# A change to a kernel

A Trainium2 kernel in Tile. Each change is traced through the code before it is run; then its result is given, and at the end why.

## The inputs

From the reference program:

~~~python
D_MODEL = 2048
BATCH = 1
SEQ = 512
DEPTH = 1
HEAD_DIM = 128
N_HEADS_A = 8
N_HEADS_B = 8
D_A = N_HEADS_A * HEAD_DIM
D_B = N_HEADS_B * HEAD_DIM
D_MIX = D_A + D_B
Q_RANK = 512
IDX_HEADS = 16
IDX_DIM = 64
TOPK_MAX = 256
N_BUCKETS = 32
MAX_DISTANCE = 128
Q_BLOCK = 128
N_GROUPS = 4
EXPERTS_PER_GROUP = 8
N_EXPERTS = N_GROUPS * EXPERTS_PER_GROUP
EXPERT_TOPK = 2
D_EXPERT = 512
MOE_BLOCK = 128
N_MOD = 6
EPS = 1e-6
IN_COLS = (Q_RANK, HEAD_DIM, HEAD_DIM, IDX_DIM, IDX_HEADS, D_B, D_B, D_B)
D_IN = sum(IN_COLS)
kernel_name = "hymba_dsa_stickbreak_hmoe_layer"
_drawn_inputs = setup_inputs
def setup_inputs(seed: int = 0) -> dict:
    key = jax.random.key(seed)
    ks = jax.random.split(key, 24)
    f = jnp.float32
    nrm = lambda k, shape, s: jax.random.normal(k, shape, f) * s
    L, D = DEPTH, D_MODEL
    return {
        "x": nrm(ks[0], (BATCH, SEQ, D), 1.0),
        "c": nrm(ks[1], (BATCH, D), 1.0),
        "w_mod": nrm(ks[2], (L, D, N_MOD * D), 0.5 * D ** -0.5),
        "b_mod": nrm(ks[3], (L, N_MOD * D), 0.02),
        "ln1_g": 1.0 + nrm(ks[4], (L, D), 0.02),
        "w_in": nrm(ks[5], (L, D, D_IN), D ** -0.5),
        "q_norm_g": 1.0 + nrm(ks[6], (L, Q_RANK), 0.02),
        "w_q_up": nrm(ks[7], (L, Q_RANK, D_A + IDX_HEADS * IDX_DIM), Q_RANK ** -0.5),
        "q_gain": 1.0 + nrm(ks[8], (L, HEAD_DIM), 0.02),
        "k_gain": 1.0 + nrm(ks[9], (L, HEAD_DIM), 0.02),
        "rel_bias": nrm(ks[10], (N_BUCKETS, N_HEADS_A), 0.5),
        "gn_a": 1.0 + nrm(ks[11], (L, D_A), 0.02),
        "gn_b": 1.0 + nrm(ks[12], (L, D_B), 0.02),
        "w_out": nrm(ks[13], (L, D_MIX, D), D_MIX ** -0.5),
        "ln2_g": 1.0 + nrm(ks[14], (L, D), 0.02),
        "router_g": nrm(ks[15], (L, D, N_GROUPS), D ** -0.5),
        "router_e": nrm(ks[16], (L, D, N_EXPERTS), D ** -0.5),
        "w_gate": nrm(ks[17], (L, N_EXPERTS, D, D_EXPERT), D ** -0.5),
        "w_up": nrm(ks[18], (L, N_EXPERTS, D, D_EXPERT), D ** -0.5),
        "w_down": nrm(ks[19], (L, N_EXPERTS, D_EXPERT, D), D_EXPERT ** -0.5),
    }
def setup_inputs(seed=0):
    import zlib
    import numpy as np
    out = dict(_drawn_inputs(seed))
    spreads = {}
    factors = {'ln1_g': 4.006,
     'q_norm_g': 4.74,
     'q_gain': 8.0,
     'k_gain': 8.0,
     'gn_a': 8.0,
     'gn_b': 7.873,
     'ln2_g': 4.507}
    for name, (base, spread) in spreads.items():
        noise = np.random.default_rng([zlib.crc32(name.encode()), seed]).standard_normal(out[name].shape)
        drawn = base * np.exp(spread * noise) if base else spread * noise
        out[name] = __import__('jax').numpy.asarray(drawn.astype(out[name].dtype))
    for name, factor in factors.items():
        out[name] = (out[name] * factor).astype(out[name].dtype)
    return out
~~~

## The kernel

This version passes the check below. Parts that the changes do not touch are left out, as marked.

~~~python
import math
from contextlib import ExitStack
import numpy as np
import concourse.bass as bass
import concourse.tile as tile
from concourse import mybir
from concourse.bass import ds
from concourse._compat import with_exitstack
F32 = mybir.dt.float32
F32R = mybir.dt.float32r
BF = mybir.dt.bfloat16
I32 = mybir.dt.int32
AF = mybir.ActivationFunctionType
OP = mybir.AluOpType
AX = mybir.AxisListType
PSUM = bass.MemoryType.PSUM
P = 128
S = 512
D = 2048
HD = 128
NA = 848
NE = 32
EPS = 1e-6
NEG = -1e30
SEL = -3e38
CAP = 64
V_SC1, V_SH1, V_SC2, V_SH2, V_LN1, V_LN2, V_C = (16 * i for i in range(7))
V_QN, V_QG, V_KG, V_GA, V_GB = 112, 116, 117, 118, 126
NV = 134
C_ID, C_US, C_CM, C_SK, C_EI, C_D8, C_D4, C_K, C_T = 0, 128, 256, 384, 400, 432, 440, 444, 508
NC_ = 516
AWAY = 4096
ORDER = ("B0", "B4", "Q2", "Q3", "Q0", "Q1", "B1", "B3", "B5")
SEGS = ("B0 B4 Q2 Q3", "Q0 Q1 B1", "B3", "B5", "O0 O1", "O2 O3 O4 O5")
MODS = (20, 2, 6, 12, 4, 17)
RATES = (1.2, 1.4, 1.1, 1.5, 0.6, 0.95, 0.2, 0.8, 0.65)
ROOM = (3, 3, 4)
PRE = 3
FAR = ("B0",)
class Lanes:
    def __init__(self, n):
        self.q, self.owed, self.k = [[] for _ in range(n)], 0.0, 0
    def add(self, lane, *gs):
        self.q[lane] += gs
    def tick(self, n=1.0):
        self.owed += n * len(self.q)
        while self.owed >= 1:
            self.owed -= 1
            q = self.q[self.k]
            self.k = (self.k + 1) % len(self.q)
            if q and next(q[0], StopIteration) is StopIteration:
                q.pop(0)
    def until(self, cond):
        while not cond():
            self.tick()
    def drain(self):
        self.until(lambda: not any(self.q))
@with_exitstack
def tile_hybrid_layer(ctx: ExitStack, tc, A, out, dbg=None):
    nc = tc.nc
    xT, w_mod, rel_bias = (A[k] for k in ("xT", "w_mod", "rel_bias"))
    w_gate, w_up, w_down = A["w_gate"], A["w_up"], A["w_down"]
    sm = ctx.enter_context(tc.tile_pool(name="sm", bufs=1))
    big = ctx.enter_context(tc.tile_pool(name="big", bufs=23))
    ps = ctx.enter_context(tc.tile_pool(name="ps", bufs=4, space=PSUM))
    ctx.enter_context(tc.manual_schedule())
    def slot(shape, dt=F32, name="b"):
        t = big.tile(shape, dt, name=name, tag="b")
        return t
    def bank(tag, name, dt=F32):
        t = ps.tile([P, 512], dt, name=name, tag=tag)
        return t
    V, G, T, SC, Q = nc.vector, nc.gpsimd, nc.tensor, nc.scalar, nc.sync
    def act(o, i, f=AF.Copy, **kw):
        return SC.activation(o, i, f, **kw)
    def mm(o, l, r, start, stop, skip=False):
        return T.matmul(o, l, r, start=start, stop=stop, skip_group_check=skip)
    def debug(name, ap):
        if dbg is not None and name in dbg:
            G.dma_start(dbg[name], ap)
    def k2(shape, name, dt=F32):
        t = sm.tile(shape, dt, name=name, tag="k2", bufs=4)
        return t
    vecs = sm.tile([P, NV], F32, name="vecs")
    cst = sm.tile([P, NC_], F32, name="cst")
    ohd = k2([32, 384], "ohd")
    relb = sm.tile([32, 8], F32, name="relb")
    Q.dma_start(vecs, A["vecs"])
    xt = []
    def load_x(c):
        t = slot([P, 4, S], name=f"xt{c}")
        for e in range(2):
            Q.dma_start(t[:, 2 * e:2 * e + 2], xT.rearrange("(c e p j) t -> c e p j t", c=4, e=2, j=2)[c, e])
        xt.append(t)
    G.dma_start(cst, A["cst"])
    G.dma_start(ohd, A["ohd"])
    G.dma_start(relb, rel_bias)
    ident = cst[:, C_ID:C_ID + 128]
    one1 = sm.tile([P, 1], F32, name="one1")
    V.memset(one1, 1.0)
    mone1 = sm.tile([P, 1], F32, name="mone1")
    V.memset(mone1, -1.0)
    ones, mones = (t.to_broadcast([P, P]) for t in (one1, mone1))
    eps = sm.tile([P, 1], F32, name="eps")
    V.memset(eps, EPS)
    negU = sm.tile([P, P], F32, name="negU")
    cmask = cst[:, C_CM:C_CM + 128]
    ustrict = cst[:, C_US:C_US + 128]
    identb = sm.tile([P, P], BF, name="identb")
    smaskb = sm.tile([P, P], BF, name="smaskb")
    nc.scalar.preload_act_table_set("natural_log_exp_and_others")
    sil = sm.tile([P, 16], F32, name="sil")
    act(sil, vecs[:, V_C:V_C + 16], AF.Exp, scale=-1.0)
    V.tensor_scalar(sil, sil, 1.0, None, op0=OP.add)
    V.reciprocal(sil, sil)
    V.tensor_tensor(sil, sil, vecs[:, V_C:V_C + 16], op=OP.mult)
    def rstd(o, i, n):
        act(o, i, AF.Ln, scale=1.0 / n, bias=eps)
        act(o, o, AF.Exp, scale=-0.5)
        t = sm.tile(list(o.shape), F32, name="rt", tag="tmp", bufs=3)
        V.scalar_tensor_tensor(t, i, n * EPS, o, op0=OP.add, op1=OP.mult)
        V.scalar_tensor_tensor(t, t, 1.0 / n, o, op0=OP.mult, op1=OP.mult)
        V.tensor_scalar(t, t, -0.5, 1.5, op0=OP.mult, op1=OP.add)
        V.tensor_tensor(o, o, t, op=OP.mult)
    w_mod_v = w_mod.rearrange("(p i) n -> p i n", i=16)
    w_g_v = w_gate.rearrange("e (c p j) f -> e c p j f", c=4, j=4)
    w_u_v = w_up.rearrange("e (c p j) f -> e c p j f", c=4, j=4)
    w_d_v = w_down.rearrange("e (j p) d -> e j p d", p=P)
    w_dc_v = w_down.rearrange("e (j p) d -> e p j d", p=P)
    SH1, SC1, G1, SH2, SC2, G2 = range(6)
    def src(it):
        k = it[0]
        if k == "m":
            _, v, c, q = it
            if c is None:
                return w_mod_v[:, q, v * D:v * D + D], [P, D]
            o, n, r = PIECES[c]
            return A["w_m1"][c, v, q].rearrange("p (r n) -> p r n", r=r), [P, r, n]
        if k == "A":
            _, c, h = it
            return A["w_a"][c, h].rearrange("p (j n) -> p j n", j=2), [P, 2, NA]
        if k == "B":
            _, n, c = it
            return A["w_b"][n, c].rearrange("e p (j n) -> p e j n", j=2), [P, 2, 2, 512]
        if k == "Q":
            return A["w_q"][it[1]].rearrange("p (j n) -> p j n", j=4), [P, 4, 512]
        if k == "O":
            _, c, q = it
            return A["w_o"][c, q].rearrange("p (j n) -> p j n", j=4), [P, 4, 512]
        if k == "g":
            return w_g_v[it[1], it[2]], [P, 4, 512]
        if k == "u":
            return w_u_v[it[1], it[2]], [P, 4, 512]
        if it[1] >= NE - 2:
            return w_dc_v[it[1]][..., 512 * it[2]:512 * it[2] + 512], [P, 4, 512]
        return w_d_v[it[1], it[2]], [P, D]
    PIECES = tuple((256 * d, 256, 8) for d in range(8))
    items = []
    def halves(w):
        return [w] if w[0] == "A" else [w + (0,), w + (1,)]
    for d, (o, n, r) in enumerate(PIECES):
        mod = [("m", v, d, q) for v in (SH1, SC1) for q in range(16 // r)]
        es = [(o // 512, o % 512 // 256 + e) for e in range(n // 256)]
        wa, wb = ([k + e for e in es] for k in (("A",), ("B", 2)))
# ... lines 165 to 169 left out
    def spread(ws, n):
        ws = [p for w in ws for p in halves(w)]
        for k, w in enumerate(ws):
            items.append(w)
            for _ in range(n * (k + 1) // len(ws) - n * k // len(ws)):
                items.append(later.pop(0))
    work = {n: [("B", int(n[1]), c) for c in range(4)] if n[0] == "B" else [("Q", int(n[1]))] for n in ORDER}
    OSEG = ((0, 0, 2), (1, 0, 2), (0, 2, 4), (1, 2, 4), (2, 0, 4), (3, 0, 4))
    work.update({f"O{k}": [("O", c, q) for q in range(a, b)] for k, (c, a, b) in enumerate(OSEG)})
    seg = [sum((work[n] for n in names.split()), []) for names in SEGS]
    for ws, n in zip(seg, MODS):
        spread(ws, n)
# ... lines 182 to 204 left out
    def later_run():
        for d in deferred:
            d[0] -= 1
        while deferred and deferred[0][0] <= 0:
            deferred.pop(0)[1]()
    modc = sm.tile([P, 64], F32, name="modc")
    a1, sh1, a2, sh2 = (modc[:, 16 * i:16 * i + 16] for i in range(4))
    accs, rowv = {}, {}
    def gemv(acc, w, s, first):
        if first:
            V.tensor_scalar(acc, w, s, None, op0=OP.mult)
        else:
            V.scalar_tensor_tensor(acc, w, s, acc, op0=OP.mult, op1=OP.add)
# ... lines 218 to 241 left out
    def first_cols(c):
        o, n, _ = PIECES[c]
        return n // 256, slice(o // 128, (o + n) // 128)
    def turned(v, c):
        pb = accs.pop((v, c))
        e, k = first_cols(c)
        row = sm.tile([P, 256 * e], F32, name="row", tag="tmp", bufs=3)
        act(row, pb[:, :256 * e])
        yield
        for m in range(e):
            for j in range(2):
                T.transpose(pb[:, 256 * m + 128 * j:256 * m + 128 * j + 128],
                            row[:, 256 * m:256 * m + 256].rearrange("r (p j) -> r j p", j=2)[:, j], ident)
        dst, bo = ((sh1, V_SH1), (a1, V_SC1))[v == SC1]
        V.tensor_reduce(dst[:, k], pb[:, :256 * e].rearrange("p (j i r) -> p j r i", i=4, r=32)[:, :, 0], axis=AX.X, op=OP.add)
# ... lines 257 to 260 left out
    def sh1_done(c):
        pb, acc = bank("at", f"sh1{c}"), accs.pop((SH1, c))
        e, k = first_cols(c)
        l = acc.rearrange("p (m q j) -> p m j q", m=e, j=2)
        for m in range(e):
            for j in range(2):
                for q in range(4):
                    qs = slice(32 * q, 32 * q + 32)
                    mm(pb[qs, 2 * m + j:2 * m + j + 1], l[:, m, j, qs], one1, True, True)
        V.tensor_tensor(sh1[:, k], pb[:, :2 * e], vecs[:, V_SH1 + k.start:V_SH1 + k.stop], op=OP.add)
# ... lines 271 to 289 left out
    def split(src_t, shape, name):
        h, l = slot(shape, F32R, name=name + "H"), slot(shape, F32R, name=name + "L")
        act(h, src_t)
        V.tensor_tensor(l, src_t, h.bitcast(F32), op=OP.subtract)
        return h, l
    def make_h(c, j):
        if j == 0:
            hH.append(slot([P, 4, S], F32R, name=f"h{c}H"))
            hL.append(slot([P, 4, S], F32R, name=f"h{c}L"))
        k = 4 * c + j
        t, h = xt[c][:, j], hH[c][:, j]
        act(t, t, AF.Identity, scale=a1[:, k:k + 1], bias=sh1[:, k:k + 1])
        act(h, t)
        V.tensor_tensor(hL[c][:, j], t, h.bitcast(F32), op=OP.subtract)
        if j == 3:
            debug(f"hH{c}", hH[c].bitcast(F32))
            debug(f"hL{c}", hL[c].bitcast(F32))
    HL, low_eng = {}, [V]
    def w_chunk(it):
        if it[0] == "A":
            HL[it] = split(raw.pop(it), [P, 2, NA], "wa")
            return
        h = it[-1]
        w = raw.pop(it[:-1]) if h else raw[it[:-1]]
        t = slot([P, 2, 2, 512], F32R, name="hl")
        s = w[:, h] if it[0] == "B" else w[:, 2 * h:2 * h + 2]
        act(t[:, 0], s)
        low_eng[0].tensor_tensor(t[:, 1], s, t[:, 0].bitcast(F32), op=OP.subtract)
        HL[it] = (t[:, 0], t[:, 1])
    AHEAD, LAG = 3, 2
    n_done = 0
    def advance(it, lag):
        nonlocal n_done
        target = it if isinstance(it, int) else items.index(it)
        while n_done <= target:
            load_to(n_done + 1 + AHEAD)
            cur = items[n_done]
            n_done += 1
            if cur[0] == "m":
                mod_chunk(*cur[1:], lag)
            else:
                w_chunk(cur)
        load_to(n_done + AHEAD)
    V.tensor_copy(identb, ident)
    V.tensor_scalar(smaskb, ustrict, -NEG, NEG, op0=OP.mult, op1=OP.add)
    V.tensor_scalar(negU, ustrict, -1.0, None, op0=OP.add)
    pb = bank("at", "b31")
    mm(pb[:8, :384], relb, ohd, True, True)
    brow = k2([8, 384], "brow")
    b31 = sm.tile([8, 1], F32, name="b31")
    V.tensor_copy(b31, pb[:8, 0:1])
    V.tensor_scalar(brow, pb[:8, :384], b31, None, op0=OP.subtract)
    dram = ctx.enter_context(tc.tile_pool(name="dram", bufs=1, space=bass.MemoryType.DRAM))
    bd = dram.tile([8, 384], F32, name="bd")
    G.dma_start(bd, brow)
    rb = sm.tile([P, S], F32, name="rb", tag="rb", bufs=2)
    pss = bank("at", "xss")
    for c in range(4):
        load_x(c)
    AHEAD = 6
    load_to(6)
    for c in range(4):
        sq = slot([P, 4, S], name=f"xsq{c}")
        act(sq, xt[c], AF.Square)
        sr = sm.tile([P, S], F32, name="sqr", tag="tmp", bufs=3)
        V.tensor_tensor(sq[:, 0:2], sq[:, 0:2], sq[:, 2:4], op=OP.add)
        V.tensor_tensor(sr, sq[:, 0], sq[:, 1], op=OP.add)
        mm(pss, ones, sr, c == 0, c == 3)
    rstd(rb, pss, D)
    def times_rb(c, js, eng):
        for j in js:
            eng.tensor_tensor(xt[c][:, j], xt[c][:, j], rb, op=OP.mult)
    times_rb(0, range(2), V)
    tb = []
    def make_tb():
        hank = slot([P, 8, 256], name="hank")
        G.dma_start(hank, bass.AP(tensor=bd.tensor, offset=bd.offset, ap=[[1, P], [384, 8], [1, 256]]))
        flip = k2([P, P], "flip")
        G.dma_start(flip, A["flip"])
        yield
        yield
        t = slot([P, 8, 256], name="tb")
        for g in range(4):
            pb = bank("at", f"tb{g}")
            mm(pb, flip, hank[:, 2 * g:2 * g + 2].rearrange("p h c -> p (h c)"), True, True)
            act(t[:, 2 * g:2 * g + 2], pb.rearrange("p (h c) -> p h c", h=2))
            yield
        tb.append(t)
    attA = slot([P, D], name="attA")
    kp, kidx, nat = attA[:, 0:512], attA[:, 512:1024], attA[:, 1024:1856].rearrange("p (t n) -> p t n", t=4)
    absw, sgnw = (attA[:, o:o + 64].rearrange("p (t n) -> p t n", t=4) for o in (1856, 1920))
    qb, kb, vb = [None, None], [None, None], [None, None]
    kb[0] = slot([P, 4, S], name="B2")
    cq_ps = [bank("mm", f"cq{i}") for i in range(4)]
    def three(o, l, r, first, last):
        mm(o, l[0], r[0], first, False, True)
        mm(o, l[0], r[1], False, False, True)
        mm(o, l[1], r[0], False, last, True)
    def add_to(o, pb, first):
        if first:
            act(o, pb)
        else:
            V.tensor_tensor(o, o, pb, op=OP.add)
    def piece(d):
        o, n, _ = PIECES[d]
        c = o // 512
        es = range(o % 512 // 256, (o % 512 + n) // 256)
        js = [2 * e + j for e in es for j in range(2)]
        A, B = ({e: HL.pop(k + (e,)) for e in es} for k in (("A", c), ("B", 2, c)))
        first, last = d == 0, d == len(PIECES) - 1
        def w(W, j, cs):
            return [t[:, j % 2, cs] for t in W[j // 2]]
        def h(j, ts=slice(0, S)):
            return hH[c][:, j, ts], hL[c][:, j, ts]
        for j in js:
            for n in range(4):
                three(cq_ps[n], w(A, j, slice(128 * n, 128 * n + 128)), h(j), first and j == 0, last and j == 3)
            yield
        if last:
            for n in range(4):
                V.tensor_copy(cq[:, n], cq_ps[n])
                act(csq[:, n], cq_ps[n], AF.Square)
        pb = bank("at", "ka")
        for j in js:
            three(pb, w(A, j, slice(512, 640)), h(j), j == js[0], j == js[-1])
        add_to(kp, pb, first)
        yield
        for i in range(2):
            pb = bank("at", "nat")
            for t in range(2):
                for j in js:
                    three(pb[:, 208 * t:208 * t + 208], h(j, slice(256 * i + 128 * t, 256 * i + 128 * t + 128)),
                          w(A, j, slice(640, 848)), j == js[0] and t == 0, j == js[-1])
            add_to(nat[:, 2 * i:2 * i + 2], pb[:, :416].rearrange("p (t n) -> p t n", t=2), first)
            yield
        for i in range(4):
            pb = bank("at", "B2")
            for j in js:
                three(pb, w(B, j, slice(128 * i, 128 * i + 128)), h(j), j == js[0], j == js[-1])
            add_to(kb[0][:, i], pb, first)
            yield
    def prepare(d):
        o, n, r = PIECES[d]
        es = [(o // 512, o % 512 // 256 + e) for e in range(n // 256)]
        for v in (SH1, SC1):
            if v == SC1 or d == 0:
                for e in es:
                    advance(("A",) + e, 0)
            for q in range(16 // r):
                advance(("m", v, d, q), 0)
                if (v, q) != (SC1, 16 // r - 1):
                    yield
            if d == 0 and v == SH1:
                for _ in turned(SH1, 0):
                    pass
        s = turned(SC1, d)
        next(s)
        yield
        if d:
            sh1_done(d)
        next(s, None)
        yield
        for c, e in es:
            for j in range(2):
                make_h(c, 2 * e + j)
        yield
        advance(("B", 2) + es[-1], 0)
    cq, csq = slot([P, 4, S], name="cq"), slot([P, 4, S], name="csq")
    def first_main():
        for it in early:
            advance(it, 0)
            yield
        yield from range(3 - PRE)
        for h in range(2):
            advance((ORDER[0][0], int(ORDER[0][1]), 0, h), 0)
            yield
    for _ in prepare(0):
        pass
    times_rb(0, range(2, 4), V)
    for d in range(len(PIECES)):
        nxt = prepare(d + 1) if d + 1 < len(PIECES) else first_main()
        for _ in piece(d):
            next(nxt, None)
        for _ in nxt:
            pass
        if d in (0, 2, 4):
            times_rb(d // 2 + 1, range(4), V)
    debug("B2", kb[0])
    AHEAD = 3
    ksq = sm.tile([P, S], F32, name="ksq", tag="tmp", bufs=3)
    act(ksq, kp, AF.Square)
    cqH, cqL = [], []
    def chain_a():
        pc = bank("at", "cqss")
        for n in range(2):
            G.tensor_tensor(csq[:, n], csq[:, n], csq[:, n + 2], op=OP.add)
        G.tensor_tensor(csq[:, 0], csq[:, 0], csq[:, 1], op=OP.add)
        yield
        mm(pc, ones, csq[:, 0], True, True)
        pk = bank("at", "kss")
        mm(pk, ones, ksq, True, True)
        kd = sm.tile([P, 4, 2, 64], F32, name="kd", tag="tmp", bufs=3)
        for r in range(2):
            V.tensor_copy(kd[:, :, r], nat[:, :, 128:192])
        yield
        rc = sm.tile([P, S], F32, name="rc", tag="rb", bufs=2)
        rk = sm.tile([P, S], F32, name="rk", tag="rb", bufs=2)
        rstd(rc, pc, 512)
        rstd(rk, pk, HD)
        h, l = (slot([P, 4, S], F32R, name=f"cqs{z}") for z in "HL")
        for n in range(4):
            V.scalar_tensor_tensor(cq[:, n], cq[:, n], vecs[:, V_QN + n:V_QN + n + 1], rc,
                                   op0=OP.mult, op1=OP.mult)
            act(h[:, n], cq[:, n])
            V.tensor_tensor(l[:, n], cq[:, n], h[:, n].bitcast(F32), op=OP.subtract)
            yield
        cqH.append(h)
        cqL.append(l)
        debug("cq", cq)
        kq = sm.tile([P, 1], F32, name="kq")
        V.tensor_tensor(kq, vecs[:, V_KG:V_KG + 1], vecs[:, V_QG:V_QG + 1], op=OP.mult)
        V.tensor_scalar(kq, kq, HD ** -0.5, None, op0=OP.mult)
        V.scalar_tensor_tensor(kp, kp, kq, rk, op0=OP.mult, op1=OP.mult)
        pt = bank("at", "kit")
        for t in range(4):
            T.transpose(pt[:, 128 * t:128 * t + 128], kd[:, t].rearrange("p r d -> p (r d)"), ident)
        act(absw, nat[:, :, 192:208], AF.Abs, scale=1.0 / 32)
        act(sgnw, nat[:, :, 192:208], AF.Sign)
        yield
        act(kidx, pt)
        debug("kp", kp)
        debug("kidx", kidx)
        yield
    qa, qi = [None, None], [None, None]
    rq = sm.tile([P, 2, 4, 4], F32, name="rq")
    qb_done, kb_done, vb_done = [False, False], [True, False], [False, False]
    mbanks = {}
    def main_b(n, c, h):
        wH, wL = HL.pop(("B", n, c, h))
        if c == 0 and h == 0:
            mbanks["b"] = [bank("mm", f"B{n}{i}") for i in range(4)]
        pm = mbanks["b"]
        for i in range(4):
            for jj in range(2):
                j = 2 * h + jj
                first, last = c == 0 and j == 0, c == 3 and j == 3
                a, b = hH[c][:, j], hL[c][:, j]
                s = slice(128 * i, 128 * i + 128)
                if n < 4:
                    mm(pm[i], wH[:, jj, s], a, first, False)
                    mm(pm[i], wH[:, jj, s], b, False, False)
                    mm(pm[i], wL[:, jj, s], a, False, last)
                else:
                    mm(pm[i], a[:, s], wH[:, jj], first, False)
                    mm(pm[i], a[:, s], wL[:, jj], False, False)
                    mm(pm[i], b[:, s], wH[:, jj], False, last)
            if c == 3 and h == 1:
                lst = (qb, kb, vb)[n // 2]
                if i == 0:
                    lst[n % 2] = slot([P, 4, S], name=f"B{n}")
                act(lst[n % 2][:, i], pm[i], scale=HD ** -0.5 if n < 2 else 1.0)
                if i == 3:
                    (qb_done, kb_done, vb_done)[n // 2][n % 2] = True
                    debug(f"B{n}", lst[n % 2])
            yield
        if n == 5 and h == 1:
            h_left[0] -= 1
    def main_q(n, h):
        wH, wL = HL.pop(("Q", n, h))
        if h == 0:
            mbanks["b"] = [bank("mm", f"Q{n}{i}") for i in range(4)]
        pm = mbanks["b"]
        for i in range(4):
            for jj in range(2):
                j = 2 * h + jj
                a, b = cqH[0][:, j], cqL[0][:, j]
                s = slice(128 * i, 128 * i + 128)
                mm(pm[i], wH[:, jj, s], a, j == 0, False)
                mm(pm[i], wH[:, jj, s], b, False, False)
                mm(pm[i], wL[:, jj, s], a, False, j == 3)
            if h == 1:
                lst = qi if n >= 2 else qa
                if i == 0:
                    lst[n % 2] = slot([P, 4, S], name=f"Q{n}")
                act(lst[n % 2][:, i], pm[i])
            yield
        if h == 1 and n < 2:
            lanes.add(2, q_norm(n))
    def q_norm(n):
        pq = bank("at", "qss")
        for i in range(4):
            sq = sm.tile([P, S], F32, name="qsq", tag="tmp", bufs=3)
            act(sq, qa[n][:, i], AF.Square)
            yield
            for tt in range(4):
                mm(pq[:, 4 * i + tt:4 * i + tt + 1], sq[:, 128 * tt:128 * tt + 128], one1, True, True)
        rstd(rq[:, n], pq[:, :16].rearrange("p (i t) -> p i t", i=4), HD)
        yield
        rq_done[n] = True
    rq_done = [False, False]
    sel = [None] * 4
    indexed, selected = [None, False, False, False], [True, False, False, False]
    def index(i):
        W = 128 * (i + 1)
        sel[i] = acc = k2([P, W], f"sel{i}")
        G.memset(acc[:, :W - 128], 0.0)
        G.tensor_copy(acc[:, W - 128:], cmask)
        for h2 in range(0, 16, 2):
            pbs = [bank("at", f"ix{k}") for k in range(2)]
            for k, pb in enumerate(pbs):
                r = slice(64 * k, 64 * k + 64)
                mm(pb[:, :W], qi[h2 // 8][r, (h2 // 2) % 4, 128 * i:128 * i + 128], kidx[r, :W], True, True)
            yield
            for k, pb in enumerate(pbs):
                rt = sm.tile([P, S], F32, name="rt", tag="tmp", bufs=3)
                act(rt[:, :W], pb[:, :W], AF.Relu, scale=absw[:, i, h2 + k:h2 + k + 1])
                V.scalar_tensor_tensor(acc, rt[:, :W], sgnw[:, i, h2 + k:h2 + k + 1], acc, op0=OP.mult, op1=OP.add)
                if k == 0:
                    yield
        debug(f"score{i}", acc)
        indexed[i] = True
        yield
    def topk(i):
        while not indexed[i]:
            yield
        W = 128 * (i + 1)
        acc = sel[i]
        for r in range(16):
            m8 = sm.tile([P, 8], F32, name="m8", tag="m8", bufs=2)
            V.max(out=m8, in_=acc)
            V.match_replace(out=acc, in_to_replace=m8, in_values=acc, imm_value=SEL)
            yield
        V.tensor_scalar(acc, acc, SEL, NEG, op0=OP.not_equal, op1=OP.mult)
        selected[i] = True
        yield
    def dsa(i, hp):
        W = 128 * (i + 1)
        ts = slice(128 * i, 128 * i + 128)
        g, h0 = hp // 2, 2 * (hp % 2)
        while not (selected[i] and rq_done[g] and tb):
            yield
        both = slot([P, 2, 2, S], name="lg")
        lg, pT = both[:, 0], both[:, 1].rearrange("p a b -> p (a b)").rearrange("p (b n) -> p b n", b=4)
        nm = sm.tile([P, 6], F32, name="nm", tag="nm", bufs=2)
        mk = cmask if i == 0 else sel[i]
        for hh in range(2):
            pb = bank("at", "lgp")
            mm(pb[:, :W], qa[g][:, h0 + hh, ts], kp[:, :W], True, True)
            yield
            V.scalar_tensor_tensor(lg[:, hh, :W], pb[:, :W], rq[:, g, h0 + hh, i:i + 1], mk,
                                   op0=OP.mult, op1=OP.add)
        if i == 0:
            V.tensor_tensor(lg[:, :, :W], lg[:, :, :W], tb[0][:, 2 * hp:2 * hp + 2, 128:], op=OP.add)
        else:
            V.tensor_tensor(lg[:, :, W - 256:W], lg[:, :, W - 256:W], tb[0][:, 2 * hp:2 * hp + 2, :], op=OP.add)
        V.reduce_max(out=nm[:, 0:2], in_=lg[:, :, :W], axis=AX.X, negate=True)
        yield
        for hh in range(2):
            act(lg[:, hh, :W], lg[:, hh, :W], AF.Exp, bias=nm[:, hh:hh + 1], accum_out=nm[:, 2 + hh:3 + hh])
        yield
        V.reciprocal(nm[:, 4:6], nm[:, 2:4])
        for hh in range(2):
            act(lg[:, hh, :W], lg[:, hh, :W], AF.Identity, scale=nm[:, 4 + hh:5 + hh])
        yield
        for b in range(0, i + 1, 2):
            n = min(2, i + 1 - b)
            pb = bank("at", "pTp")
            for k in range(n):
                for hh in range(2):
                    T.transpose(pb[:, 256 * k + 128 * hh:256 * k + 128 * hh + 128],
                                lg[:, hh, 128 * (b + k):128 * (b + k) + 128], ident)
            yield
            act(pT[:, b:b + n], pb[:, :256 * n].rearrange("p (k n) -> p k n", k=n))
        yield
        po = bank("at", "po")
        for b in range(i + 1):
            mm(po[:, :256], nat[:, b, 0:128], pT[:, b], b == 0, b == i)
        yield
        act(qa[g][:, h0:h0 + 2, ts], po[:, :256].rearrange("p (h t) -> p h t", h=2))
        dsa_left[0] -= 1
    dsa_left = [16]
    ssb = [None, None]
    pk = [slice(o, o + 512 - 128 * j) for j, o in enumerate((0, 512, 896, 1152))]
    todo, weighed = list(range(8)), []
    def stick(h):
        g, hh = divmod(h, 4)
        q, k = qb[g], kb[g]
        opened[0] += 1
        buf = slot([P, 1664], name="st")
        tot = buf[:, 1152:1664]
        for js in ((2, 3), (1,), (0,)):
            o = pk[js[0]].start
            at = {j: slice(pk[j].start - o, pk[j].stop - o) for j in js}
            n = at[js[-1]].stop
            z = bank("at", "z")[:, :n]
            for j in js:
                zj = z[:, at[j]]
                mm(zj, k[:, hh, 128 * j:128 * j + 128], q[:, hh, 128 * j:], j == js[0], False, True)
                mm(zj[:, 0:128], identb, smaskb, False, False, True)
            yield
            e = buf[:, o:o + n]
            act(e, z, AF.Abs)
            act(e, e, AF.Exp, scale=-1.0)
            act(e, e, AF.Ln, bias=one1)
            yield
            V.scalar_tensor_tensor(e, z, 0.0, e, op0=OP.max, op1=OP.add)
            yield
            if js == (2, 3):
                mm(z[:, 128:256], mones, e[:, 256:384], False, False, True)
                G.tensor_tensor(tot[:, 384:], e[:, 128:256], e[:, 256:384], op=OP.add)
            else:
                mm(z[:, 128:], mones, tot[:, 128 * js[0] + 128:], False, False, True)
            for j in js:
                mm(z[:, at[j]], negU, e[:, at[j]], False, j == js[-1], True)
            if js == (1,):
                G.tensor_tensor(tot[:, 256:], tot[:, 256:], e[:, 128:], op=OP.add)
            if js[0]:
                G.tensor_copy(tot[:, 128 * js[0]:128 * js[0] + 128], e[:, 0:128])
            yield
            act(e, z, AF.Exp)
            yield
        weighed.append((h, buf))
    def stick_pv(h, buf):
        g, hh = divmod(h, 4)
        po = bank("at", "pob")
        for j in (3, 2, 1, 0):
            mm(po[:, 128 * j:], vb[g][:, j, 128 * hh:128 * hh + 128], buf[:, pk[j]], j == 3, j == 0, True)
        yield
        act(qb[g][:, hh], po)
        if ssb[g] is None:
            ssb[g] = k2([P, S], f"ssb{g}")
            act(ssb[g], po, AF.Square)
        else:
            t = sm.tile([P, S], F32, name="sqt", tag="tmp", bufs=3)
            act(t, po, AF.Square)
            G.tensor_tensor(ssb[g], ssb[g], t, op=OP.add)
        stick_left[0] -= 1
        opened[0] -= 1
        yield
    opened = [0]
    def room():
        return ROOM[0] if len(todo) > 4 else ROOM[1] if dsa_left[0] else ROOM[2] if h_left[0] > 2 else 5
    def sticks(left=0):
        while stick_left[0] > left:
            if weighed and vb_done[weighed[0][0] // 4]:
                yield from stick_pv(*weighed.pop(0))
            elif len(todo) > left and opened[0] < room() and kb_done[todo[0] // 4] and qb_done[todo[0] // 4]:
                yield from stick(todo.pop(0))
            else:
                yield
    stick_left = [8]
    oS = {}
    def norm_o(n, o, gn):
        while (dsa_left, stick_left)[n][0]:
            yield
        if n == 0:
            ss = [k2([P, S], "ssa")]
            act(ss[0], o[0][:, 0], AF.Square)
            for h in range(1, 8):
                sq = sm.tile([P, S], F32, name="osq", tag="tmp", bufs=3)
                act(sq, o[h // 4][:, h % 4], AF.Square)
                G.tensor_tensor(ss[0], ss[0], sq, op=OP.add)
                yield
        else:
            ss = ssb[:1]
            V.tensor_tensor(ss[0], ssb[0], ssb[1], op=OP.add)
        yield
        pb = bank("at", f"on{n}")
        for g, sq in enumerate(ss):
            mm(pb, ones, sq, g == 0, g == len(ss) - 1)
        r = sm.tile([P, S], F32, name=f"ro{n}", tag="rb", bufs=2)
        yield
        rstd(r, pb, 1024)
        yield
        for g in range(2):
            while not h_left[0] <= 2:
                yield
            h, l = (slot([P, 4, S], F32R, name=f"o{n}{g}{z}") for z in "HL")
            for hh in range(5):
                if hh < 4:
                    k = gn + 4 * g + hh
                    V.scalar_tensor_tensor(o[g][:, hh], o[g][:, hh], vecs[:, k:k + 1], r, op0=OP.mult, op1=OP.mult)
                    act(h[:, hh], o[g][:, hh])
                if hh:
                    i = hh - 1
                    V.tensor_tensor(l[:, i], o[g][:, i], h[:, i].bitcast(F32), op=OP.subtract)
                    if i % 2:
                        yield
            oS[n, g] = h, l
            debug(f"o{n}{g}", o[g])
    h_left = [4]
    lanes = Lanes(4)
    main = []
    for n in ORDER:
        main += [(n[0], int(n[1])) + (c, h) if n[0] == "B" else (n[0], int(n[1]), h)
                 for c in range(4 if n[0] == "B" else 1) for h in range(2)]
    def steps(name, rate):
        for it in (it for it in main if it[0] + str(it[1]) == name):
            advance(it, LAG)
            nx = main.index(it) + (2 if name in FAR else 1)
            if nx < len(main):
                advance(main[nx], LAG)
            for _ in (main_b if it[0] == "B" else main_q)(*it[1:]):
                lanes.tick(rate)
            later_run()
    lanes.add(0, chain_a())
    lanes.add(1, make_tb())
    steps("B0", 0.5)
    lanes.drain()
    lanes.add(2, sticks(4))
    lanes.add(3, sticks(4))
    steps("B4", RATES[0])
    steps("Q2", RATES[0])
    steps("Q3", RATES[0])
    low_eng[0] = G
    lanes.add(0, index(1), index(2), index(3), sticks())
    lanes.add(1, topk(1), topk(2), topk(3), norm_o(0, qa, V_GA))
    steps("Q0", RATES[1])
    steps("Q1", RATES[1])
    lanes.add(2, *(dsa(i, hp) for i in range(4) for hp in (0, 2)), sticks())
    lanes.add(3, *(dsa(i, hp) for i in range(4) for hp in (1, 3)), sticks(), norm_o(1, qb, V_GB))
    steps("B1", RATES[2])
    steps("B3", RATES[3])
    low_eng[0] = V
    steps("B5", RATES[4])
    lanes.until(lambda: (0, 1) in oS)
    out_v = out.rearrange("(t p) d -> p t d", p=P)
    x1 = []
    ssx = sm.tile([P, 4, 4], F32, name="ssx")
    Rs = slot([P, 2, 16, 36], name="router")
    R0, R3 = Rs[:, 0], Rs[:, 1]
    G.dma_start(R0, A["router"].rearrange("p (j n) -> p j n", j=16))
    rowb = sm.tile([P, 36], F32, name="rowb")
    rt = [None]
    oneb = sm.tile([P, 1], BF, name="oneb")
    tokv = sm.tile([P, 4, 5], BF, name="tokv")
    def router_b():
        V.tensor_copy(identb, ustrict)
        V.tensor_copy(oneb, one1)
        V.tensor_copy(tokv[:, :, 0:2].rearrange("p t n -> p n t"),
                      cst[:, C_T:C_T + 8].rearrange("p (n t) -> p n t", n=2))
        pb = bank("at", "rowb")
        for j in range(16):
            mm(pb[:, :36], sh2[:, j:j + 1].to_broadcast([P, P]), R0[:, j], j == 0, j == 15)
        V.tensor_copy(rowb, pb[:, :36])
    def router_w():
        V.tensor_tensor(R3, R0, a2[:, :, None].to_broadcast([P, 16, 36]), op=OP.mult)
    def main_o(c, q, h, start, stop):
        wH, wL = HL.pop(("O", c, q, h))
        if start:
            mbanks["b"] = [bank("mm", f"O{c}{i}") for i in range(4)]
        if q == 0 and h == 0:
            xc = slot([P, 4, 512], name=f"x1_{c}")
            Q.dma_start(xc, A["x"][c].rearrange("p (t d) -> p t d", t=4))
            x1.append(xc)
        pm = mbanks["b"]
        if (c, q, h) == (0, 1, 0):
            router_w()
        oH, oL = oS[q // 2, q % 2]
        for t in range(4):
            ts = slice(128 * t, 128 * t + 128)
            for jj in range(2):
                j = 2 * h + jj
                first, last = start and jj == 0, stop and jj == 1
                mm(pm[t], oH[:, j, ts], wH[:, jj], first, False)
                mm(pm[t], oH[:, j, ts], wL[:, jj], False, False)
                mm(pm[t], oL[:, j, ts], wH[:, jj], False, last)
            if (c, q, h) == (3, 3, 1):
                add_up(c, t, pm)
                keep(c, t)
                if t:
                    turn(c, t - 1)
                if t > 1:
                    route(c, t - 2)
            yield
        if stop:
            if c == 3:
                turn(c, 3)
                route(c, 2)
                route(c, 3)
                V.tensor_reduce(rs, ssx, axis=AX.X, op=OP.add)
                rstd(r2, rs, D)
            while len(deferred) > (2 if c == 3 else 0):
                later_run()
            if c < 3:
                late = []
                for t in range(4):
                    if t == 3:
                        late.pop(0)()
                    late.append(scaled(c, t, pm))
                for f in late:
                    f()
                if q == 3:
                    keep(c)
                    lanes.add(0, resid(c))
    r2, rs = (sm.tile([P, 4], F32, name=n) for n in ("r2", "rs"))
    x1T = {}
    def scaled(c, t, pm):
        tmp = sm.tile([P, S], F32, name="mix", tag="tmp", bufs=3)
        V.tensor_tensor(tmp, pm[t], rowv[G1][:, 512 * c:512 * c + 512], op=OP.mult)
        return lambda: V.tensor_tensor(x1[c][:, t], x1[c][:, t], tmp, op=OP.add)
    def add_up(c, t, pm):
        scaled(c, t, pm)()
    x1d = dram.tile([S, D], F32, name="x1d")
    def keep(c, t=None):
        ts = slice(0, 4) if t is None else slice(t, t + 1)
        G.dma_start(x1d.rearrange("(t p) d -> p t d", p=P)[:, ts, 512 * c:512 * c + 512], x1[c][:, ts])
    def turn(c, t):
        pt = bank("at", "x1t")
        for j in range(4):
            T.transpose(pt[:, 128 * j:128 * j + 128], x1[c][:, t].rearrange("p (k j) -> p j k", j=4)[:, j], ident)
        x1T[t] = sm.tile([P, S], F32, name="x1T", tag="rb", bufs=2)
        jk = sm.tile([P, S], F32, name="jk", tag="tmp", bufs=3)
        if (c, t) == (3, 3):
            act(jk, x1[c][:, t], AF.Square, accum_out=ssx[:, t, c:c + 1])
            act(x1T[t], pt)
        else:
            act(x1T[t], pt)
            act(jk, x1[c][:, t], AF.Square, accum_out=ssx[:, t, c:c + 1])
    def route(c, t):
        for j in range(4):
            mm(rt[0][:, 36 * t:36 * t + 36], x1T[t][:, 128 * j:128 * j + 128], R3[:, 4 * c + j],
               c == 0 and t == 0 and j == 0, c == 3 and t == 3 and j == 3, True)
    def resid(c):
        if c == 0:
            rt[0] = bank("at", "router")
        if c == 2:
            router_b()
        for t in range(5):
            if t < 4:
                turn(c, t)
            if t:
                route(c, t - 1)
            yield
        debug(f"x1_{c}", x1[c])
    seg_of = {("O", c, q, h): k for k, (c, a, b) in enumerate(OSEG) for q in range(a, b) for h in range(2)}
    main_os = list(seg_of)
    ends = {("O", c, b - 1, 1) for c, a, b in OSEG}
    starts = {("O", c, a, 0) for c, a, b in OSEG}
    for k, it in enumerate(main_os):
        if it == ("O", 0, 2, 0):
            lanes.until(lambda: (1, 1) in oS)
        if k == len(main_os) - 1:
            advance(n_phase1 - 1, 1)
            lanes.drain()
            xg = [slot([P, D], name="xg0")]
            G.memset(xg[0], 0.0)
        advance(main_os[min(k + 1, len(main_os) - 1)], LAG)
        for _ in main_o(*it[1:], it in starts, it in ends):
            lanes.tick(RATES[5 + min(seg_of[it], 3)])
        if k < len(main_os) - 1:
            later_run()
    lanes.drain()
    load_to(n_phase1 + 16)
    def st(shape, name):
        return sm.tile(shape, F32, name=name)
# ... lines 946 to 952 left out
    def part(shape):
        n, o = math.prod(shape[1:]), used[0]
        used[0] += n
        v = scratch[:, o:o + n]
        return v if len(shape) == 2 else v.rearrange("p (a b) -> p a b", a=shape[1])
    def bc(v, n):
        return v[:, :, None].to_broadcast([P, 4, n])
    def exps(o, i, m, n, name):
        z = part([P, 4])
        V.tensor_tensor(o, i, bc(m, n), op=OP.subtract)
        act(o, o, AF.Exp)
        V.tensor_reduce(z, o, axis=AX.X, op=OP.add)
        V.reciprocal(z, z)
        return z
    def first_max(oh, m, i, order, n, name):
        V.reduce_max(out=m, in_=i, axis=AX.X)
        V.tensor_tensor(oh, i, bc(m, n), op=OP.is_equal)
        V.tensor_tensor(oh, oh, order[:, None, :].to_broadcast([P, 4, n]), op=OP.mult)
        w = part([P, 4])
        V.reduce_max(out=w, in_=oh, axis=AX.X)
        V.tensor_tensor(oh, oh, bc(w, n), op=OP.is_equal)
    slotk = cst[:, C_SK:C_SK + 16]
    pg, ohg, mg = part([P, 4, 4]), part([P, 4, 4]), part([P, 4])
    d4, d8 = cst[:, C_D4:C_D4 + 4], cst[:, C_D8:C_D8 + 8]
    first_max(ohg, mg, gl, d4, 4, "fmg")
    tmp = sm.tile([P, 4, 4, 8], F32, name="lsel", tag="tmp", bufs=3)
# ... lines 979 to 987 left out
    M, Mu = k2([P, 2, 4, 32], "M"), sm.tile([P, 4, 32], BF, name="Mu")
    def spread_out(o, oh):
        V.tensor_tensor(o.rearrange("p t (g e) -> p t g e", g=4), ohg[:, :, :, None].to_broadcast([P, 4, 4, 8]),
                        oh[:, :, None, :].to_broadcast([P, 4, 4, 8]), op=OP.mult)
# ... lines 992 to 1006 left out
    ohk = sm.tile([P, 4, 2, 64], BF, name="ohk", tag="tmp", bufs=3)
    V.tensor_tensor(ohk, cst[:, None, None, C_K:C_K + 64].to_broadcast([P, 4, 2, 64]),
                    pm0[:, :, :, None].to_broadcast([P, 4, 2, 64]), op=OP.is_equal)
    pf = bank("at", "first")
    for t in range(4):
        mm(pf[:, 0:5], ohk[:, t].rearrange("p e k -> p (e k)"), tokv[:, t], t == 0, t == 3)
    f5, g0 = st([P, 5], "f5"), sm.tile([P, 6], F32, name="gs", tag="gs", bufs=3)
    gi0 = sm.tile([P, 2], I32, name="gi0")
# ... lines 1015 to 1018 left out
    HALF = D // 2
# ... lines 1020 to 1029 left out
    posE = sm.tile([P, 4, 32], F32, name="posE", tag="tmp", bufs=3)
    V.tensor_tensor(posE, pos,
                    cst[:, None, C_EI:C_EI + 32].to_broadcast([P, 4, 32]), op=OP.add)
    key = st([P, 2, 4], "key")
    for i in range(2):
        kt = sm.tile([P, 4, 32], F32, name="kt", tag="tmp", bufs=3)
# ... lines 1036 to 1052 left out
    def match(sk):
        oT = k2([P, S], "oT", F32R)
        t1 = sm.tile([P, S], F32, name="t1", tag="tmp", bufs=3)
        V.tensor_scalar(t1, rows[:, 0], sk, None, op0=OP.is_equal)
        V.scalar_tensor_tensor(oT, rows[:, 1], sk, t1, op0=OP.is_equal, op1=OP.add)
        return oT
    def find(sk, xs):
        oT = match(sk)
        g = sm.tile([P, 6], F32, name="gs", tag="gs", bufs=3)
        gi = sm.tile([P, 1], I32, name="gi", tag="gi", bufs=3)
        t2 = sm.tile([P, S], F32, name="t2", tag="tmp", bufs=3)
# ... lines 1064 to 1068 left out
        t3 = sm.tile([P, S], F32, name="t3", tag="tmp", bufs=3)
        V.scalar_tensor_tensor(t3, oT.bitcast(F32), 1.0, rrow, op0=OP.mult, op1=OP.mult, accum_out=g[:, 2:3])
        return oT, g
    def gates(sk, g):
        for i in range(2):
            t2 = sm.tile([P, S], F32, name="t2", tag="tmp", bufs=3)
            V.scalar_tensor_tensor(t2, rows[:, i], sk, rows[:, 2 + i], op0=OP.is_equal, op1=OP.mult,
                                   accum_out=g[:, 3 + i:4 + i])
        V.tensor_tensor(g[:, 5:6], g[:, 3:4], g[:, 4:5], op=OP.add)
        return g[:, 5:6]
    def normed(xs, g, cs=slice(0, D)):
        V.tensor_scalar(xs[:, cs], xs[:, cs], g[:, 2:3], None, op0=OP.mult)
    def turn_x(xe, xs, c):
        pb = bank("at", "ga")
        for j in range(4):
            T.transpose(pb[:, 128 * j:128 * j + 128],
                        xs[:, 512 * c:512 * c + 512].rearrange("p (k j) -> p j k", j=4)[:, j], ident)
        for j in range(4):
            k = 4 * c + j
            act(xe[:, k], pb[:, 128 * j:128 * j + 128], AF.Identity, bias=sh2[:, k:k + 1], scale=a2[:, k:k + 1])
    def turn_first(xe, xs):
        for h, eng in enumerate((SC, V)):
            pb = bank("at", f"ga{h}")
            for i in range(2):
                T.transpose(pb[:, 128 * i:128 * i + 128],
                            xs[:, 0:512].rearrange("p (k j) -> p j k", j=4)[:, 2 * h + i], ident)
            for i in range(2):
                k, s = 2 * h + i, slice(128 * i, 128 * i + 128)
                if h:
                    V.tensor_scalar(xe[:, k], pb[:, s], a2[:, k:k + 1], sh2[:, k:k + 1], op0=OP.mult, op1=OP.add)
                else:
                    act(xe[:, k], pb[:, s], AF.Identity, bias=sh2[:, k:k + 1], scale=a2[:, k:k + 1])
    acc = x1
    def gated(y, g, yH, yL, q):
        cs = slice(512 * q, 512 * q + 512)
        yt = sm.tile([P, S], F32, name="yt", tag="tmp", bufs=3)
        V.scalar_tensor_tensor(yt, y, g, rowv[G2][:, cs], op0=OP.mult, op1=OP.mult)
        act(yH[:, cs], yt)
        V.tensor_tensor(yL[:, cs], yt, yH[:, cs].bitcast(F32), op=OP.subtract)
    def combine(oT, yH, yL, q, t, tag="at"):
        pb = bank(tag, "cb")
        cs = slice(512 * q, 512 * q + 512)
        ts = slice(128 * t, 128 * t + 128)
        mm(pb, oT[:, ts], yH[:, cs], True, False)
        mm(pb, oT[:, ts], yL[:, cs], False, True)
        return lambda: V.tensor_tensor(acc[q][:, t], pb, acc[q][:, t], op=OP.add)
    def add_pair(oT, yH, yL):
        for q in range(4):
            for f in [combine(oT, yH, yL, q, t, "mm") for t in range(4)]:
                f()
            yield
    def last_pair(oT, yH, yL):
        for q in range(4):
            for t in range(4):
                combine(oT, yH, yL, q, t)()
                if t % 2:
                    Q.dma_start(out_v[:, t - 1:t + 1, 512 * q:512 * q + 512], acc[q][:, t - 1:t + 1])
                yield
    AH = 12
    base = n_phase1
    def need(i, k, e, c):
        load_to(base + i + 1 + (14 if i < 8 else AH))
        return raw.pop((k, e, c))
    def flat(g):
        for _ in g:
            pass
    def gate_fn(pb):
        sg = sm.tile([P, S], F32, name="sg", tag="rb", bufs=2)
        act(sg, pb, AF.Silu)
        return sg
    def hidden(sg, pb):
        u = sm.tile([P, S], F32, name="u", tag="rb", bufs=2)
        V.tensor_tensor(u, sg, pb, op=OP.mult)
        return u
    def hidden_t(u):
        pt = bank("at", "uT")
        for f in range(4):
            T.transpose(pt[:, 128 * f:128 * f + 128], u[:, 128 * f:128 * f + 128], ident)
        uT = k2([P, S], "uT")
        act(uT, pt)
        return uT
    def down(py, uT, f, ws):
        for r in range(2):
            hs = slice(64 * r, 64 * r + 64)
            mm(py[hs], uT[:, 128 * f + 64 * r:128 * f + 64 * r + 64], ws[r], f == 0, f == 3, True)
# ... lines 1154 to 1156 left out
    for pb, col in zip(row_ps, (key[:, 0], key[:, 1], r2, gt[:, 0], gt[:, 1])):
        for t in range(4):
            mm(pb[:, 128 * t:128 * t + 128], col[:, t:t + 1].to_broadcast([P, P]), ident, True, True)
    for c in range(4):
        normed(xg[0], g, slice(512 * c, 512 * c + 512))
    turn_first(xe, xg[0])
    def make_rows():
        rows, more = slot([P, 4, S], name="rows"), slot([P, 2, S], name="more")
        G.dma_start(more[:, 1], A["toki"])
        for dst, pb in zip((rows[:, 0], rows[:, 1], more[:, 0], rows[:, 2], rows[:, 3]), row_ps):
            act(dst, pb)
        xg.append(slot([P, D], name="xg1"))
        G.memset(xg[1], 0.0)
        return rows, more[:, 0], more[:, 1]
    done = iter(())
    NP = NE // 2
# ... lines 1173 to 1207 left out
        py = [bank("mm", f"y{q}") for q in range(4)]
# ... lines 1209 to 1238 left out
    toti = sm.tile([P, 1], I32, name="toti")
# ... lines 1240 to 1243 left out
    with tc.If(reg > 0):
# ... lines 1245 to 1257 left out
        with tc.For_i(0, reg, 1):
            oc = ov[:, 264:272]
            ei = sm.tile([P, 1], I32, name="ei")
# ... lines 1261 to 1263 left out
            V.tensor_scalar(oc[:, 1:2], oc[:, 0:1], 512.0, None, op0=OP.mult)
            V.tensor_scalar(ohe, cst[:, C_EI:C_EI + 32], oc[:, 1:2], None, op0=OP.is_equal)
            V.tensor_tensor(j32, end, nbk, op=OP.subtract)
            V.tensor_tensor(j32, j32, ohe, op=OP.mult)
# ... lines 1268 to 1303 left out
_CST = None
def _constants():
    p = np.arange(128)
    cst = np.zeros((128, NC_), np.float32)
    cst[:, C_ID:C_ID + 128] = np.eye(128)
    cst[:, C_CM:C_CM + 128] = np.where(p[None, :] > p[:, None], NEG, 0.0)
    cst[:, C_US:C_US + 128] = (p[:, None] < p[None, :])
    key = (p // 64) * 512 + p % 64
    cst[:, C_SK:C_SK + 16] = key[:, None] + 1024 * np.arange(16)[None, :]
    cst[:, C_EI:C_EI + 32] = 512 * np.arange(32)[None, :]
    cst[:, C_D8:C_D8 + 8] = np.arange(8, 0, -1)[None, :]
    cst[:, C_D4:C_D4 + 4] = np.arange(4, 0, -1)[None, :]
    cst[:, C_K:C_K + 64] = np.arange(64)[None, :] - AWAY
    cst[:, C_T:C_T + 4] = 2 * p[:, None]
    cst[:, C_T + 4:C_T + 8] = 256 * np.arange(4)[None, :] - 2 * AWAY
    flip = (p[:, None] + p[None, :] == 127).astype(np.float32)
    d = 255 - np.arange(384)
# ... lines 1321 to 1323 left out
    ohd = ((b[None, :] == np.arange(32)[:, None]) & (d >= 0)[None, :]).astype(np.float32)
    return cst, ohd, flip
def _prepare(inputs):
    f = lambda n: np.asarray(inputs[n])
# ... lines 1328 to 1331 left out
    vecs = np.concatenate(
        [fold8(bm[1]), fold8(bm[0]), fold(bm[4]), fold(bm[3]), fold8(f("ln1_g")), fold(f("ln2_g")),
         f("c").reshape(128, 16), tall(f("q_norm_g")), tall(f("q_gain")), tall(f("k_gain")), tall(f("gn_a")),
         tall(f("gn_b"))], axis=1)
    cst, ohd, flip = _constants()
    w_in = f("w_in")[0]
    a = {
# ... lines 1339 to 1345 left out
        "rel_bias": f("rel_bias"), "w_gate": f("w_gate")[0], "w_up": f("w_up")[0], "w_down": f("w_down")[0],
        "router": fold(np.concatenate([f("router_g")[0], f("router_e")[0]], axis=1)), "vecs": vecs, "b_gate": bm[[2, 5]], "cst": cst, "ohd": ohd, "flip": flip,
        "toki": np.tile(np.arange(512, dtype=np.float32) - AWAY, (128, 1)),
    }
    return {k: np.ascontiguousarray(v) for k, v in a.items()}
def kernel(**inputs):
    import concourse.bacc as bacc
    from concourse.bass_utils import run_bass_kernel_spmd
    arrays = _prepare(inputs)
    nc = bacc.Bacc("TRN2", target_bir_lowering=False, num_devices=1)
    aps = {n: nc.dram_tensor(f"in_{n}", a.shape, mybir.dt.from_np(a.dtype), kind="ExternalInput").ap()
           for n, a in arrays.items()}
    o = nc.dram_tensor("out_0_dram", (512, 2048), F32, kind="ExternalOutput").ap()
    with tile.TileContext(nc) as tc:
        tile_hybrid_layer(tc, aps, o)
    r = run_bass_kernel_spmd(nc, [{f"in_{n}": a for n, a in arrays.items()}], core_ids=[0])
    return r.results[0]["out_0_dram"].reshape(1, 512, 2048)
~~~

## The check

Each version is built for the chip and then run in the instruction-level simulator with its race detector on. The run must end, and the outputs must be finite and agree with the reference within bounds. A version can fail by a data race, a semaphore race, a deadlock, NaN or inf, wrong values, a read of memory that it has not written, or a refusal by the build. The simulator fills memory that was never written with NaN and refuses most reads of bytes that still belong to an earlier tile. Tile gives a tile its slot at its first write; tiles of one tag take their slots in the order in which the code first writes them, while other ready work may be reordered; a deadlock over slots is found when the kernel is built. The race detector takes semaphore waits and drains, with what follows from them, as order. Queue order serves between TensorE's matmuls and transposes, except in the row-tile case below; on another engine it does not order a compute instruction's write after an earlier compute instruction's read, whatever the distance. It also counts as data races, when nothing orders them, two engines on one PSUM bank and 32-partition quadrant, reads included; two matmuls from different row tiles of one tiling mode into one bank and quadrant; and two Pool instructions in which different Q7 cores both read or both write the same 16 partitions, the cores being counted from each operand's start partition. A wait on an engine's compute instruction covers its earlier compute instructions. Most reads of SBUF or PSUM bytes last written under another tensor's name are refused, padding included.

## Change 1, to the kernel above

~~~diff
--- before.py
+++ after.py
@@ -30,8 +30,8 @@
 C_ID, C_US, C_CM, C_SK, C_EI, C_D8, C_D4, C_K, C_T = 0, 128, 256, 384, 400, 432, 440, 444, 508
 NC_ = 516
 AWAY = 4096
-ORDER = ("B0", "B4", "Q2", "Q3", "Q0", "Q1", "B1", "B3", "B5")
-SEGS = ("B0 B4 Q2 Q3", "Q0 Q1 B1", "B3", "B5", "O0 O1", "O2 O3 O4 O5")
+ORDER = ("B0", "Q2", "Q3", "B4", "Q0", "Q1", "B1", "B3", "B5")
+SEGS = ("B0 Q2 Q3 B4", "Q0 Q1 B1", "B3", "B5", "O0 O1", "O2 O3 O4 O5")
 MODS = (20, 2, 6, 12, 4, 17)
 RATES = (1.2, 1.4, 1.1, 1.5, 0.6, 0.95, 0.2, 0.8, 0.65)
 ROOM = (3, 3, 4)
@@ -798,12 +798,12 @@
     lanes.drain()
     lanes.add(2, sticks(4))
     lanes.add(3, sticks(4))
-    steps("B4", RATES[0])
     steps("Q2", RATES[0])
     steps("Q3", RATES[0])
     low_eng[0] = G
     lanes.add(0, index(1), index(2), index(3), sticks())
     lanes.add(1, topk(1), topk(2), topk(3), norm_o(0, qa, V_GA))
+    steps("B4", RATES[0])
     steps("Q0", RATES[1])
     steps("Q1", RATES[1])
     lanes.add(2, *(dsa(i, hp) for i in range(4) for hp in (0, 2)), sticks())
~~~

### Trace

1. Hunks.
 - `ORDER`: B4 moves behind Q2 and Q3, altering `work`, `main` and the use of `HL`.
 - `SEGS`: the first segment keeps its ten weights and `MODS[0]` = 20, but `items` now runs B0, Q2, Q3, B4.
 - `steps("B4", RATES[0])` moves below `low_eng[0] = G` and the two `lanes.add` lines. It touches `vb[0]`, pool tag "b" (bufs=23), the "mm" and "at" banks and "tmp".

2. Do the orders agree? `main` follows `ORDER`, `items` follows `SEGS`, and the `steps` calls run B0, Q2, Q3, B4, Q0. All three match, so every `HL.pop` finds its key. Q2 reads `cqH[0]`; `chain_a` appends it, and `lanes.drain()` after B0 finishes that generator.

3. Does `low_eng[0] = G` make an illegal operand? For B4 the call is `low_eng[0].tensor_tensor(t[:, 1], s, t[:, 0].bitcast(F32), op=OP.subtract)`: all SBUF, full 128 partitions. The Trainium skill bars GpSimd from PSUM, which this call does not touch, and the passing version already makes the same call on GpSimd for `B1`, so this is legal. Tile orders the ACT write of `t[:, 0]` before it.

4. Does `index` read anything unready? It reads `qi[0]`, `qi[1]`, `kidx`, `absw`, `sgnw`. Q2 and Q3 have been emitted before the lane is added and `chain_a` has drained. Closed by `lst[n % 2] = slot(...)` in `main_q` running earlier.

5. Who consumes stick buffers now? `sticks` opens a head once `kb_done[0]` (True) and `qb_done[0]` (set by B0) hold. It runs `stick_pv` only if `vb_done[weighed[0][0] // 4]`, which B4 sets at c == 3, h == 1, i == 3. With eight heads, `room()` is `ROOM[0]` = 3 while `len(todo) > 4`. Pops leave 7, 6, 5, so three "st" buffers open. One `stick` yields 5 times for each of three groups, 15 in all. Q2 and Q3 each give 8 ticks at 1.2, about 19 per lane, so the third buffer opens within Q3. All three stay live until B4 ends, because `po` still has to read them.

6. Live tag "b" tiles in B4, counted by later uses:
 - `hH` 4 and `hL` 4: 8.
 - `attA`, `kb[0]`, `qb[0]`, `tb`: 12.
 - `cqH`, `cqL`, still needed by Q0 and Q1: 14.
 - `qi[0]`, `qi[1]`: 16. Does index finish early and free them? Each `index` yields 17 times, three make 51; B4 gives 32 ticks at 1.2, about 38. Index(3) still reads them after B4.
 - three "st": 19.

7. Weights on top. With 20 halves and 20 modulation items, one "m" follows each half. `steps` advances to the current and the next half, so two `hl` tiles live while the current one is multiplied. Then `load_to(n_done + AHEAD)` with AHEAD = 3 suggests three further items. After a half h = 1 has been prepared these are m, the next chunk, m: three raw tiles. After h = 0 they are m, the same chunk's h = 1 (raw still held), m: also three. That is 5, giving 24 in mid B4. The bodies of `load_to` and `mod_chunk` are left out, so the raw count rests on the visible arguments and `src` shapes.

8. Does that count contradict the passing order? There, mid B4 had 14 + 3 st + 5 = 22, and `vb[0]` at its end makes exactly 23. At Q2's slot, `vb[0]` is done and the sticks' PV frees its buffers, leaving 14 + 1 + 1 or so, plus qi. So the estimate tops out at 23 in the old code, equal to the pool.

9. The end of the new B4: 19 + `vb[0]` = 20; the next half is Q0 h = 0, with raws Q0 and Q1 and two `hl`: 24 again. Can a slot come free first? The "st" tiles need `stick_pv`, which reads `vb[0]`, first written after the tiles being asked for. The `qi` tiles await later index matmuls, `cqH`/`cqL` await Q0 and Q1, and `hH`/`hL` await B1, B3 and B5. Each release lies behind the first write that wants a slot, and first writes of a tag keep code order. That is a cycle.

10. PSUM: "mm" still takes four banks per unit; "at" takes four in rotation with `index`, `stick` and `stick_pv`, each used promptly. The "k2" tag gains `sel[1..3]` earlier; `ohd`, `brow` and `flip` are already finished, and `ssb[0]` is the fourth, so it fits there.

11. The foremost fault is slot exhaustion in "big": qi's two tiles and three stick buffers are now held together through B4, against 23 slots. It would be met at build time, before any value is computed. The remaining doubt is the hidden loading code. The forecast is a deadlock over slots.

Verdict before the run: it deadlocks (chance of passing: 10 in 100).

### Result

The version deadlocked.

~~~text
DeadlockException: Deadlock detected!
Tile st_2081 (needed by I-2087, InstActivation from kernel.py::75) is waiting for a slot of tag 'b' of pool 'big' (bufs=23); all of that tag's slots are held by B0_1861, B2_164, Q2_1955, Q3_2070, accv4_1449, attA_163, cqsH_1635, cqsL_1636, h0H_232, h0L_233, h1H_551, h1L_552, h2H_892, h2L_893, h3H_1233, h3L_1234, hl_2061, st_1894, st_1900, tb_1640, w_B_4_0_2001, w_m_2_None_0_2059, w_m_4_None_15_2005.
If the tiles on a line above must be live at the same time, raise bufs= for their tag or give some of them another tag.
  line 1359, in kernel: with tile.TileContext(nc) as tc:
~~~

## Trying a fix

Step 11 found it; step 5 placed it. Tile `st_2081`, wanted by I-2087, is the third stick buffer, while `st_1894`, `st_1900`, `Q2_1955` and `Q3_2070` sit among the 23 holders. A repair must cap early sticks and weight prefetch until `Q1` ends.

~~~diff
--- before.py
+++ after.py
@@ -34,6 +34,6 @@
 SEGS = ("B0 Q2 Q3 B4", "Q0 Q1 B1", "B3", "B5", "O0 O1", "O2 O3 O4 O5")
 MODS = (20, 2, 6, 12, 4, 17)
-RATES = (1.2, 1.4, 1.1, 1.5, 0.6, 0.95, 0.2, 0.8, 0.65)
-ROOM = (3, 3, 4)
+RATES = (1.2, 2.0, 1.1, 1.5, 0.6, 0.95, 0.2, 0.8, 0.65)
+ROOM = (2, 3, 4)
 PRE = 3
 FAR = ("B0",)
@@ -787,5 +787,5 @@
         for it in (it for it in main if it[0] + str(it[1]) == name):
             advance(it, LAG)
-            nx = main.index(it) + (2 if name in FAR else 1)
+            nx = main.index(it) + (2 if name in FAR else 1 if AHEAD else 0)
             if nx < len(main):
                 advance(main[nx], LAG)
@@ -799,4 +799,5 @@
     lanes.add(2, sticks(4))
     lanes.add(3, sticks(4))
+    AHEAD = 0
     steps("Q2", RATES[0])
     steps("Q3", RATES[0])
@@ -809,4 +810,5 @@
     lanes.add(2, *(dsa(i, hp) for i in range(4) for hp in (0, 2)), sticks())
     lanes.add(3, *(dsa(i, hp) for i in range(4) for hp in (1, 3)), sticks(), norm_o(1, qb, V_GB))
+    AHEAD = 3
     steps("B1", RATES[2])
     steps("B3", RATES[3])
~~~

With two sticks, B4 holds 19 tiles; one `hl`, one raw and a likely second accumulator make 22. Q0 and Q1 peak near 23. The raised `RATES[1]` should finish heads 0 to 3 and `q_norm(0)` before B1, so `dsa` starts about where it did. The hidden loader and the tight later phases, B1 to B5, remain the risk: a new interleaving there could want a twenty-fourth slot. Passing is more likely than not. Chance of passing: 66 in 100.

The patched version deadlocked.

~~~text
DeadlockException: Deadlock detected!
Tile md22_4287 (needed by I-4288, InstMatmult from kernel.py::77) is waiting for a slot of tag 'at' of pool 'ps' (bufs=4); all of that tag's slots are held by on0_4276, z_4207, z_4210, z_4219.
If the tiles on a line above must be live at the same time, raise bufs= for their tag or give some of them another tag.
  line 1361, in kernel: with tile.TileContext(nc) as tc:
~~~

### A second try, on top of the first

The run shows the first fault gone: tag `b` is no longer named, and a fault over PSUM banks shows instead. Tile `md22_4287`, wanted by I-4288, finds all four `at` slots held by `on0_4276`, `z_4207`, `z_4210` and `z_4219`. Three `stick` generators each keep a `z` over their yields. `norm_o` takes `on0` and yields before `rstd` reads it, so a fourth lane holds a bank between calls. Likely `later_run` then runs the deferred end of modulation 2 in that gap, wanting a fifth; every holder's last reader is emitted later, so nothing frees one. The moved schedule lined these up. The repair must leave one bank free between lane calls: moving the yield before the allocation does so, for `on1` too, and keeps the number of calls.

~~~diff
--- before.py
+++ after.py
@@ -755,9 +755,9 @@
             V.tensor_tensor(ss[0], ssb[0], ssb[1], op=OP.add)
         yield
+        yield
         pb = bank("at", f"on{n}")
         for g, sq in enumerate(ss):
             mm(pb, ones, sq, g == 0, g == len(ss) - 1)
         r = sm.tile([P, S], F32, name=f"ro{n}", tag="rb", bufs=2)
-        yield
         rstd(r, pb, 1024)
         yield
~~~

`norm_o` now allocates, fills and reads its bank in one call, so the three `z` tiles leave one slot for the deferred work, whose earlier banks appear released in the message. Later lane calls keep their positions, so the claims on `big` should stay where they were. The risk is a further slot fault in B5 or the output phase that this stop hid; the failing build had already come far, which favours a pass. Chance of passing: 72 in 100.

The patched version passed the check.

The run confirms that both slot faults are gone; it was not on a chip. The patch cures them, keeping the new order. It gives up the third early stick and, from Q2 to Q1, prefetch and lookahead. "must cap early sticks and weight prefetch" is unproven: no hunk of the first try ran alone, and its tile counts rest partly on the left-out loader and `mod_chunk`. That `later_run` wanted the bank was guessed from left-out lines. `q_norm`, `index`, `dsa` and `stick_pv` still keep banks over yields, so the patch does not ensure a free bank between lane calls under another schedule.

## Why change 1 failed

A pool tag has only its `bufs` slots, and a tile that finds none free waits for a holder's last use. Where the engine work leading to that use stands behind the waiting write, ordering stops. Before the change, B4 ran right after B0: `vb[0]` let stick buffers retire before `Q2` and `Q3` took slots. PSUM tags obey the same rule: a bank kept over a `yield` counts against every other lane and against deferred work.

On a chip. The build stops while the instructions are being ordered, so no program exists and nothing reaches a chip.

The trace in hindsight. Steps 5 and 9 decided it: stick buffers cannot retire before `vb[0]`, while `qi` takes two more slots.

Step 5's "All three stay live until B4 ends" is false: two hold slots and the third never gets one. Step 7's "24 in mid B4" misplaces the stop, which comes in Q3's second half. Its total agrees only because a second `hl` was counted and `accv4` omitted: 18 + `accv4` + one `hl` + three raw = 23, and the third `st` makes 24. Step 9's stop at B4's end is not reached. Step 11 repeats step 5's error: `Q2`, `Q3` and three stick buffers are not held together.

Step 8's totals for the passing order omit accumulators and rest, like step 7, on left-out loading code. The first message settles the raw count at that stop: three.

Step 10's "each used promptly" is too kind to the "at" banks: `stick` keeps `z` over several yields, and `norm_o` kept its bank over one. After the first try, a lineup of these stopped the build. The patched version closes the `norm_o` gap.

To carry over. When work units in a kernel with a tight slot pool are reordered, check which tiles wait for the delayed unit's output, and count every holder, accumulators included, at each later first write of a tile of that tag. Count the PSUM banks that generators keep over a yield in the same way, since a new schedule can line them up.
